# A change to a kernel

A Trainium2 kernel in raw Bass. Each change is traced through the code before it is run; then its result is given, and at the end why.

## The inputs

From the reference program:

~~~python
D_MODEL = 1024
BATCH = 1
SEQ = 2048
DEPTH = 2
DEC_BATCH = 1
DEC_SEQ = 64
PAST_LEN = 1024
CHUNK = 64
N_MIXERS = 2
E_A = D_MODEL
CONV_W = 31
CONV_STATE = CONV_W - 1
E_B = 2 * D_MODEL
H_B = 8
DH_B = E_B // H_B
SGU_CHUNK = 128
EPS = 1e-6
N_A = (DEPTH + 1) // 2
N_B = DEPTH // 2
kernel_name = "chunk_causal_conformer_gmlp_hybrid_step"
_drawn_inputs = setup_inputs
def setup_inputs(seed: int = 0) -> dict:
    key = jax.random.key(seed)
    ks = jax.random.split(key, 20)
    f32 = jnp.float32
    n = jax.random.normal
    return {
        "x_prompt": n(ks[0], (BATCH, SEQ, D_MODEL), f32),
        "x_sample": n(ks[1], (DEC_BATCH, DEC_SEQ, D_MODEL), f32),
        "state_conv": n(ks[2], (N_A, DEC_BATCH, CONV_STATE, E_A), f32) * 0.5,
        "pre_norm_g": 1.0 + 0.02 * n(ks[3], (DEPTH, D_MODEL), f32),
        "post_norm_g": 1.0 + 0.02 * n(ks[4], (DEPTH, D_MODEL), f32),
        "a_w_in": n(ks[5], (N_A, D_MODEL, 3 * E_A), f32) * D_MODEL ** -0.5,
        "a_conv_w": n(ks[6], (N_A, CONV_W, E_A), f32) * CONV_W ** -0.5,
        "a_conv_b": 0.02 * n(ks[7], (N_A, E_A), f32),
        "a_ln_g": 1.0 + 0.02 * n(ks[8], (N_A, E_A), f32),
        "a_ln_b": 0.02 * n(ks[9], (N_A, E_A), f32),
        "a_w_out": n(ks[10], (N_A, E_A, D_MODEL), f32) * E_A ** -0.5,
        "b_w_in": n(ks[11], (N_B, D_MODEL, 3 * E_B), f32) * D_MODEL ** -0.5,
        "b_ln_g": 1.0 + 0.02 * n(ks[12], (N_B, E_B), f32),
        "b_ln_b": 0.02 * n(ks[13], (N_B, E_B), f32),
        "b_w_s": n(ks[14], (N_B, H_B, SGU_CHUNK, SGU_CHUNK), f32) * SGU_CHUNK ** -0.5,
        "b_s_bias": 1.0 + 0.02 * n(ks[15], (N_B, H_B, SGU_CHUNK), f32),
        "b_w_out": n(ks[16], (N_B, E_B, D_MODEL), f32) * E_B ** -0.5,
    }
def setup_inputs(seed=0):
    import zlib
    import numpy as np
    out = dict(_drawn_inputs(seed))
    spreads = {}
    factors = {'post_norm_g': 2.692,
     'a_ln_g': 2.868,
     'a_ln_b': 3.126,
     'b_ln_g': 2.904,
     'b_ln_b': 2.776,
     'b_s_bias': 6.014}
    for name, (base, spread) in spreads.items():
        noise = np.random.default_rng([zlib.crc32(name.encode()), seed]).standard_normal(out[name].shape)
        drawn = base * np.exp(spread * noise) if base else spread * noise
        out[name] = __import__('jax').numpy.asarray(drawn.astype(out[name].dtype))
    for name, factor in factors.items():
        out[name] = (out[name] * factor).astype(out[name].dtype)
    return out
~~~

## The kernel

This version passes the check below. Parts that the changes do not touch are left out, as marked.

~~~python
from contextlib import ExitStack
import concourse.bass as bass
from concourse import mybir
P = 128
D = 1024
EA = 1024
EB = 2048
N_PROMPT, N_SAMPLE = 2048, 64
NT = N_PROMPT + N_SAMPLE
TAPS = 31
EVEN, ODD = 16, 15
HIST = TAPS - 1
GROUPS = 8
KD = D // P
KB = EB // P
JA = EA // P
NTILES = 17
# ... lines 18 to 35 left out
NG = (1, 2)
GW = tuple(t // n for t, n in zip(TH, NG))
# ... lines 38 to 42 left out
SPLITS = (slice(0, 2), slice(2, 5), "B22", "T4")
# ... lines 44 to 51 left out
def rows(t):
    return N_SAMPLE if t == NTILES - 1 else P
# ... lines 54 to 70 left out
def build(nc, x, x_t, wa_in, wa_out, wb_v, wb_uz, wb_out, hist, conv_w, chan_par, pre_g, post_g, b_gb, ws_t, s_bias,
          consts, y_out, conv_out, v_out):
# ... lines 73 to 77 left out
    y_d = nc.dram_tensor("y_scratch", [NTILES, P, KD, P], fp32).ap()
    zs_d = nc.dram_tensor("silu_z_scratch", [NTILES, P, KD, P], fp32).ap()
    x1_d = nc.dram_tensor("x1_scratch", [NT, D], fp32).ap()
    v_d = nc.dram_tensor("v_scratch", [NT, EB], fp32).ap()
    s_d = nc.dram_tensor("s_scratch", [NTILES, P, KB, P], fp32).ap()
    ctx = ExitStack()
    with ctx:
# ... lines 85 to 97 left out
        def sem(name):
            return ctx.enter_context(nc.semaphore(name))
# ... lines 100 to 103 left out
        ss1 = g("ss1", [P, NTILES])
        rn1 = g("rn1", [P, NTILES])
        half_neg = g("half_neg", [P, NTILES])
# ... lines 107 to 116 left out
        r27 = g("r27", [P, 2])
        ss_end = g("ss_end", [P, 1])
        vbs = g("vbs", [P, len(TILES[1]), NQ, 6])
        vmv = g("vmv", [P, NTILES, 2])
        vrs = g("vrs", [P, NTILES])
# ... lines 122 to 133 left out
        Woh = r("Woh", [P, KD, D], f32r)
        wo_at = r.at
        Wol = r("Wol", [P, KD, D], f32r)
        rawo = Region(wo_at, r2_at)("rawo", [P, KD, D])
# ... lines 138 to 152 left out
        for i, (at, end) in enumerate(((r1_at, r2_at), (r2_at, c_at))):
            r = Region(at, end)
            Wbh.append(r(f"Wbh{i}", [P, KD, D], f32r))
            at = r.at
            Wbl.append(r(f"Wbl{i}", [P, KD, D], f32r))
            rawb.append(Region(at, end)(f"rawb{i}", [P, KD, D]))
# ... lines 159 to 168 left out
        xt = [r(f"xt{i}", [P, D]) for i in range(2)] + [rc(f"xt{i}", [P, D]) for i in range(2, 6)]
        xn = [r(f"xn{i}", [P, D]) for i in range(2)]
        xc = [Region(m_at + 8192 + 4096 * i, top)(f"xc{i}", [P, KD, P]) for i in range(2)]
        gpre = r("gpre", [P, D])
# ... lines 173 to 182 left out
        unread = [Region(r2_at + KD * WIDTH[1] * 4 + 4 * D * i, c_at)(f"unread{i}", [P, D]) for i in range(8)]
# ... lines 184 to 186 left out
        for h in range(2):
# ... lines 188 to 197 left out
            o.xn = [r(f"xo{h}{i}", [P, D]) for i in range(2)]
            r = Region(w_at, e_at)
            o.sh.append(r(f"sh{h}1", [P, KD, P], f32r))
            o.x1 = [r(f"x1{h}{i}", [P, D]) for i in range(2)]
            o.t = r(f"to{h}", [P, D])
            if h == 1:
                r = Region(m_at + 3 * KD * P * 4, w_at)
            o.gpost = r(f"gpa{h}", [P, D])
            o.gpre = r(f"gpb{h}", [P, D])
# ... lines 207 to 236 left out
        for h, sums in enumerate(((("S1", r1_at, r1_at + 8192), ("S2", r1_at + 32768, r1_at + 40960),
# ... lines 238 to 241 left out
            for i in range(2):
                for k in range(2):
                    part = (slice(None), slice(k * KH, (k + 1) * KH), slice(i * TH[h], (i + 1) * TH[h]))
# ... lines 245 to 251 left out
        all_k = slice(0, KH)
        SR = [{"S1": [(all_k, at(r1_at + 8192, "S1r0", [P, KH, TH[0]])[:, :, :])],
# ... lines 254 to 256 left out
              {"S1": [(all_k, at(r1_at, "S1r1", [P, KH, TH[1]])[:, :, :])],
               "S2": [(all_k, at(r1_at + 32768, "S2r1", [P, KH, TH[1]])[:, :, :])],
               "S3": [(slice(0, 3), at(r1_at + 41472, "S3ra", [P, 3, TH[1]])[:, :, :]),
                      (slice(3, 4), at(m_at + 10240, "S3rb", [P, 1, TH[1]])[:, :, :])],
# ... lines 261 to 265 left out
        t7b = at(r2_at + 65536, "t7b", [P, D])
# ... lines 267 to 270 left out
        x7 = [at(o, f"x7{i}", [P, D]) for i, o in enumerate((w_at + 16384, w_at + 20480))]
        t7, gpb = at(e_at, "t7", [P, D]), at(e_at + 4096, "gpb", [P, D])
        raw_ahead = [at(e_at + 4096 * i, f"rawa{i}", [P, D]) for i in range(2)]
# ... lines 274 to 276 left out
        PS = ctx.enter_context(nc.psum_tensor("PS", [P, 8, 512], fp32))
        def banks(b, n=2):
            return PS[:, b:b + n, :].rearrange("p b n -> p (b n)")
# ... lines 280 to 300 left out
        o_nr, o_nrm, o_sil, o_sz, o_sh, o_sl, o_main, o_row = (sem(f"o_{n}") for n in
            ("nr", "nrm", "sil", "sz", "sh", "sl", "main", "row"))
        o_sq, o_r2, o_pm, o_post = (sem(f"o_{n}") for n in ("sq", "r2", "pm", "post"))
# ... lines 304 to 314 left out
        u_ldv, u_gb, u_sub, u_vn, u_vom, u_vo, u_add, u_mix, u_mev, u_sst, u_vst = (sem(f"u_{n}") for n in
            ("ldv", "gb", "sub", "vn", "vom", "vo", "add", "mix", "mev", "sst", "vst"))
        q_raw, q_sum, q_copy, q_add, q_s, q_shi, q_slo = (sem(f"q_{n}") for n in
            ("raw", "sum", "copy", "add", "s", "shi", "slo"))
        b_hi, b_lo, b_g = sem("b_hi"), sem("b_lo"), sem("b_g")
        b_lds = [sem(f"b_lds{i}") for i in range(3)]
        b_end = sem("b_end")
# ... lines 322 to 403 left out
        def q_cols(h, part, sub):
            c0 = TH[h] * part + GW[h] * (sub % NG[h])
            return slice(c0, c0 + GW[h])
# ... lines 407 to 437 left out
        def rows_of(dram, t):
            return dram[t * P:t * P + rows(t), :]
        def tiled(dram, h, j):
            full = dram[TILES[h][0]:TILES[h][0] + 8, :, j, :].rearrange("t p n -> p t n")
            return full, dram[NTILES - 1, :, j, 0:N_SAMPLE]
        def oi(t):
            return t if t < 8 else t + 8
        def bi(t):
            return t + 8 if t < 8 else t + NTILES
        def x_loads(slot):
            return sum(1 for t in range(NTILES) if x_slot(t) == slot)
# ... lines 449 to 460 left out
        def s7_before(t):
            return bi(max(u for u in TILES[half_of(t)] if u < t and S7_SLOTS[u] == S7_SLOTS[t])) + 1
# ... lines 463 to 465 left out
        TAIL = NTILES - 1
        def low_half(t):
            return slice(rows(t), 2 * rows(t))
        def b_tile(t):
            return {NTILES - 2: NTILES - 1, NTILES - 1: NTILES - 2}.get(t, t)
        def b_rows(t):
            return rows(b_tile(t))
        def b_pair(t):
            return (0, 4, 2)[(t - TILES[half_of(t)][0]) % 3]
# ... lines 475 to 478 left out
        def _(sp):
            def x_load(t):
# ... lines 481 to 484 left out
                sp.dma_start(xt[x_slot(t)][0:rows(t), :], rows_of(x, t)).then_inc(n1_ld[x_slot(t)], 16)
# ... lines 486 to 515 left out
            def o_load_y(t):
                h = half_of(t)
                if t == TILES[h][0]:
                    sp.wait_ge(a_yst, c_stored(JA * (h + 1) - 1))
                    if h == 0:
                        sp.wait_ge(n1_lo, NTILES)
# ... lines 522 to 525 left out
            def o_load_z(t):
# ... lines 527 to 533 left out
                if t >= TILES[h][0] + 2:
                    sp.wait_ge(o_main, oi(t) - 1)
                sp.dma_start(ob[h].zb[t % 2][:, :, 0:rows(t)], zs_d[t, :, :, 0:rows(t)]).then_inc(o_ldz[t % 2], 16)
            def o_load_x(t):
# ... lines 538 to 541 left out
                sp.dma_start(ob[h].x1[t % 2][0:rows(t), :], rows_of(x, t)).then_inc(o_ldx[t % 2], 16)
            def o_loads(h):
# ... lines 544 to 548 left out
                else:
                    sp.wait_ge(o_main, bi(7) + 1)
                sp.dma_start(ob[h].gpost[:, :], post_g[0:1, :].to_broadcast([P, D])).then_inc(o_g, 16)
                o_load_x(first)
                sp.dma_start(ob[h].gpre[:, :], pre_g[1:2, :].to_broadcast([P, D])).then_inc(o_g2, 16)
# ... lines 554 to 563 left out
            def v_load(h, q):
                s = NQ * h + q
                for k in range(KD):
                    if q == 0 and k % 2 == 0:
                        sp.wait_ge(o_row, 4 * h + k // 2 + 1)
                    if k == 0 and q == 1:
                        sp.wait_ge(o_main, oi(TILES[h][-1]) + 1)
# ... lines 571 to 608 left out
            def vt_load(h, j):
                c0, first = slice(j * P, (j + 1) * P), TILES[h][0]
# ... lines 611 to 635 left out
                if h == 1 and k == 0:
                    sp.wait_ge(u_mm, q_mm(h, "M5", last))
                if h == 1 and k == 6:
                    sp.wait_ge(u_mm, q_mm(h, "M4", last))
                    sp.wait_ge(u_mu, q_gated(h, 1, KB - 1))
                sp.dma_start(b_raw(h, i), wb_out[k * P:(k + 1) * P, :]).then_inc(w_raw[k], 16)
            def s_load(t, part=1):
                h, i = half_of(t), t - TILES[half_of(t)][0]
                ks, done = slice(0, KB), s7_landed(t)[0]
                if in_parts(t) and part == 0:
                    ks = slice(0, EARLY)
                    sp.wait_ge(u_sst, 16 * KB * h + 16 * (h + 1) * EARLY)
                    if t == 1:
                        sp.wait_ge(a_yst, c_stored(NBLK - 1))
                    else:
                        sp.wait_ge(u_mm, q_mm(h, "M6" if i else "M7", SUBS[h] - 1))
                if in_parts(t) and part == 1:
                    ks, done = slice(EARLY, KB), b_ldp
                    sp.wait_ge(u_sst, u_stored(h))
                if i == 2:
                    sp.wait_ge(u_mev, KB * (h + 1))
                    if h == 1:
                        sp.wait_ge(u_vst, 16 * KB)
                if i >= 3:
                    sp.wait_ge(o_main, s7_before(t))
                sp.dma_start(st7[s7_slot(t)][:, ks, 0:b_rows(t)], s_d[b_tile(t), :, ks, 0:b_rows(t)]).then_inc(done, 16)
            def b_load_x(t):
                if t >= 2:
                    sp.wait_ge(b_st[t % 2], 16 * (t // 2))
                sp.dma_start(x7[t % 2][0:b_rows(t), :], rows_of(x1_d, b_tile(t))).then_inc(n1_ld[t % 2], 16)
            def q_stage(h):
                vt_load(h, 0)
                if h == 0:
                    sp.wait_ge(q_slo, s_split(h, "S3"))
                    sbb_load(h)
                for j in range(KB):
                    if j + 1 < KB:
                        for b in ("B12", "B22", "B11", "B21"):
                            q_load(h, b, j + 1)
                        vt_load(h, j + 1)
                    if h == 0:
                        for part in range(3):
                            c_loads(("U", j, part))
            def b_stage(h):
                first, n = TILES[h][0], len(TILES[h])
                if h == 1:
                    wb_load(h, 0)
                s_load(first, 0)
                s_load(first + 1, 0)
                if h == 0:
                    for i in AHEAD:
                        wb_load(h, i)
                for i in range(h, AHEAD[0]):
                    wb_load(h, i)
                if h == 1:
                    for i in AHEAD:
                        wb_load(h, i)
                for i in range(AHEAD[-1] + 1, KB):
                    wb_load(h, i)
                s_load(first, 1)
                s_load(first + 1, 1)
                s_load(first + 2)
                sp.wait_ge(b_lo, KB * h + AHEAD[-1] + 1)
                sp.dma_start(gpb[:, :], post_g[1:2, :].to_broadcast([P, D])).then_inc(b_g, 16)
                b_load_x(first)
                b_load_x(first + 1)
                for i in range(n):
                    for t in s7_next(h, i):
                        s_load(t)
                    if i + 2 < n:
                        b_load_x(first + i + 2)
                    if h == 0 and i == 3:
                        sp.wait_ge(o_main, bi(3) + 1)
                        o_load_y(8)
                        o_load_z(8)
                        o_load_y(9)
                        o_load_y(10)
                if h == 0:
                    for k in range(KD):
# ... lines 715 to 723 stand in the diff
            for t in range(1, 3):
                x_load(t)
            a_load(0)
            for t in range(3, 5):
                x_load(t)
            a_load(1)
            x_load(5)
            a_load(2)
            for t in range(6, 8):
                x_load(t)
            sp.dma_start(par[:, :], chan_par).then_inc(ld_filters, 16)
            sp.dma_start(c_d[:, :, HIST + N_PROMPT:2 * HIST + N_PROMPT], hist).then_inc(ld_hist, 16)
            for t in range(8, 10):
                x_load(t)
                x_turned(t)
            sp.wait_ge(n1_sc, 6)
            sp.dma_start(cw[:, :, :], conv_w).then_inc(ld_filters, 16)
            x_load(10)
            x_load(11)
            x_turned(10)
            for n in range(2 * UNITS_A):
                if n >= 3 and 12 + n < NTILES:
                    x_load(12 + n)
                if n + 3 < 2 * UNITS_A:
                    a_load(n + 3)
                if n < 3:
                    x_load(12 + n)
                if n == 2:
                    c_load(0)
                for t in X_TURNED.get(n, ()):
                    x_turned(t)
                c_loads(("A", n))
                if 25 <= n < 25 + KD:
                    wo_load(0, n - 25)
                if n == 41:
                    o_load_y(0)
                    o_load_z(0)
                    o_load_y(1)
                    o_load_y(2)
            o_loads(0)
            v_stage(0)
            q_stage(0)
            b_stage(0)
            o_loads(1)
            v_stage(1)
            q_stage(1)
            b_stage(1)
        @block.gpsimd
        def _(pool):
            eps_sums = [0]
            def add_eps(src):
                nc.gpsimd.tensor_scalar(src, src, EPS, None, ALU.add).then_inc(p_eps, 1)
                eps_sums[0] += 1
                pool.wait_ge(p_eps, eps_sums[0])
            def rsqrt(src, dst, n, done):
                add_eps(src[0:n])
                nc.gpsimd.tensor_tensor(dst[0:n], src[0:n], half_neg[0:n, 0:1], ALU.pow).then_inc(done, 1)
            def a_low(n):
                pool.wait_ge(a_hi, n + 1)
                pool.wait_ge(a_lo, n)
                nc.gpsimd.tensor_tensor(kp(Wl[n % 3]), kp(raw[n % 3]), kp(Wh[n % 3]).bitcast(fp32), ALU.subtract)\
                    .then_inc(a_lo, 1)
            def a_low_added(n):
                pool.wait_ge(a_hi, a_turned(n))
                nc.gpsimd.dma_start(kp(Wl[n % 3]), wa_in[n % UNITS_A, :, :], accum_op=ALU.add).then_inc(a_lot[n % 3], 16)
            def n1_rsqrt(t):
                pool.wait_ge(n1_sq, t + 1)
                s = slice(t, t + 1)
                rsqrt(ss1[:, s], rn1[:, s], rows(t), n1_r)
            def c_store(b):
                h, j = b // JA, b % JA
                pool.wait_ge(a_prod, a_count(UNITS_A * h + 3 * j + 1, NCH[h] - 1))
                c0 = HIST + ORG[h]
                nc.gpsimd.dma_start(c_d[j, :, c0:c0 + 1024], cs[:, 0:1024]).then_inc(a_cst, 16)
                if h == 1:
                    nc.gpsimd.dma_start(c_d[j, :, PADDED - N_SAMPLE:PADDED], cs[:, 1024:1088]).then_inc(a_cst, 16)
            def z_store(b):
                h, j = b // JA, b % JA
# ... lines 802 to 817 left out
            def o_step(h, i):
                first, n = TILES[h][0], len(TILES[h])
                if 0 <= i - 1 < n:
                    t = first + i - 1
                    pool.wait_ge(o_sq, oi(t) + 1)
# ... lines 823 to 825 left out
                if 0 <= i - 1 < n:
# ... lines 827 to 829 left out
                    nc.gpsimd.dma_start(rows_of(x1_d, t), ob[h].x1[t % 2][0:rows(t), :]).then_inc(o_st[t % 2], 16)
                if h == 0 and 0 <= i < n:
                    y_stores(("O", i))
            def v_stage(h):
# ... lines 834 to 843 left out
                s = slice(first, first + n)
# ... lines 845 to 852 left out
            def q_add_ahead(h, b, j):
# ... lines 854 to 859 left out
                else:
# ... lines 861 to 863 left out
                    one_in, two_in, op = "T3", "B11", ALU.add
# ... lines 865 to 883 left out
            def b_end_rsqrt(t):
                n, s = b_rows(t), slice(t % 2, t % 2 + 1)
                add_eps(ss7[0:n, s])
                pool.wait_ge(o_sq, bi(t) + 2)
                nc.gpsimd.tensor_tensor(ss7[0:n, s], ss7[0:n, s], ss_end[0:n, :], ALU.add).then_inc(p_sum, 1)
                pool.wait_ge(p_sum, 1)
                nc.gpsimd.tensor_tensor(r27[0:n, s], ss7[0:n, s], half_neg[0:n, 0:1], ALU.pow).then_inc(o_r2, 1)
# ... lines 891 to 896 left out
            def b_stage(h):
                for i, t in enumerate(TILES[h]):
                    pool.wait_ge(o_sq, bi(t) + 1)
                    if t == NTILES - 1:
                        b_end_rsqrt(t)
                        continue
                    rsqrt(ss7[:, t % 2:t % 2 + 1], r27[:, t % 2:t % 2 + 1], b_rows(t), o_r2)
                    pool.wait_ge(o_post, bi(t) + 1)
                    nc.gpsimd.dma_start(rows_of(y_out, b_tile(t)), x7[t % 2][0:b_rows(t), :]).then_inc(b_st[t % 2], 16)
# ... lines 906 to 917 left out
            for n in range(2 * UNITS_A):
                h, j, m = unit_a(n)
                for i in (2 * n, 2 * n + 1):
                    if 9 + i < NTILES:
# ... lines 922 to 943 left out
            for s in range(2):
                pool.wait_ge(b_st[s], 16 * len(range(s, NTILES - 1, 2)))
        @block.scalar
        def _(act):
            def square_mean(out, src, acc_out, done):
                nc.scalar.activation(out, src, ACT.Square, scale=D ** -0.5, accum_out=acc_out).then_inc(done, 1)
# ... lines 950 to 968 left out
            def a_chunk(n, c):
# ... lines 970 to 974 left out
                if m == 0:
# ... lines 976 to 978 left out
                    nc.scalar.activation(cs[:, c0:c0 + w], PS[:, p % A_BANKS, 0:w], ACT.Sigmoid).then_inc(a_sig, 1)
                if m == 2:
# ... lines 981 to 983 left out
                    nc.scalar.activation(zc[:, c0:c0 + w], PS[:, p % A_BANKS, 0:w], ACT.Silu).then_inc(a_zs, 1)
# ... lines 985 to 1002 left out
            def o_square(t):
                h, n, s = half_of(t), rows(t), t % 2
                act.wait_ge(o_main, oi(t) + 1)
# ... lines 1006 to 1013 left out
                square_mean(ob[h].xn[s][0:n, :], banks(2 * s)[0:n, :], ss3[0:n, s:s + 1], o_sq)
            def n2_square(t):
                h, n, s = half_of(t), rows(t), t % 2
                act.wait_ge(o_post, oi(t) + 1)
                square_mean(ob[h].xn[s][0:n, :], ob[h].x1[s][0:n, :], ss2[0:n, s:s + 1], n2_sq)
            def o_high(t):
                o, n, s = ob[half_of(t)], rows(t), t % 2
                act.wait_ge(o_sz, t + 1)
                if t >= TILES[half_of(t)][0] + 2:
                    act.wait_ge(o_main, oi(t) - 1)
# ... lines 1024 to 1050 left out
            def v_stage(h):
# ... lines 1052 to 1062 left out
                for q in range(NQ):
                    for i in range(n):
# ... lines 1065 to 1080 left out
                        if first + i == TAIL:
                            nc.scalar.activation(vb[u % 5][0:m, :], PS[low_half(TAIL), v_bank(h, q, i), :], ACT.Copy)\
                                .then_inc(t_copy, 1)
                            act.wait_ge(t_sum, q + 2)
                        nc.scalar.activation(vb[u % 5][0:m, :], PS[0:m, v_bank(h, q, i), :], ACT.Gelu).then_inc(v_gel, 1)
# ... lines 1086 to 1114 left out
            def s_high(h, n, parts=None):
# ... lines 1116 to 1119 left out
                for ks, raw in SR[h][n][parts or slice(None)]:
                    nc.scalar.activation(QAh[h][n][:, ks, :], raw, ACT.Copy).then_inc(q_shi, 1)
            def copy_ab(h, sub):
# ... lines 1123 to 1127 left out
                nc.scalar.activation(PS[:, 1 + sub % 2, 0:GW[h]], PS[:, 0, 0:GW[h]], ACT.Copy).then_inc(q_copy, 1)
            def copy_bc(h, sub):
# ... lines 1130 to 1134 left out
                nc.scalar.activation(PS[:, 3, 0:GW[h]], PS[:, 1 + sub % 2, 0:GW[h]], ACT.Copy).then_inc(q_copy, 1)
            def copy_m7(h, sub):
# ... lines 1137 to 1139 left out
                nc.scalar.activation(m7[h][sub % 2][:, :], PS[:, 4, 0:GW[h]], ACT.Copy).then_inc(q_copy, 1)
            def gelu_11(h, sub):
# ... lines 1142 to 1147 left out
                nc.scalar.activation(gu[h][:, q_cols(h, 0, sub)], PS[:, 0, 0:GW[h]], ACT.Gelu).then_inc(u_gel, 1)
# ... lines 1149 to 1156 left out
            def silu_12(h, sub):
# ... lines 1158 to 1165 left out
                nc.scalar.activation(sz[:, q_cols(h, 0, sub)], PS[:, 3, 0:GW[h]], ACT.Silu).then_inc(u_silu, 1)
            def q_stage(h):
# ... lines 1168 to 1170 left out
                s_high(h, "S3", slice(0, 1))
                if h == 0:
                    copy_ab(h, 0)
                if h == 1:
                    s_high(h, "S3", slice(1, 2))
# ... lines 1176 to 1231 left out
            def t_high(t, part=1):
                h, i = half_of(t), t - TILES[half_of(t)][0]
                ks = slice(0, KB)
                if in_parts(t) and part == 0:
                    ks = slice(0, EARLY)
                    if i == 0:
                        act.wait_ge(u_mm, q_mm(h, ("M5", "M2")[h], SUBS[h] - 1))
                if in_parts(t) and part == 1:
                    ks = slice(EARLY, KB)
# ... lines 1241 to 1243 left out
                if i >= 3:
                    act.wait_ge(o_main, s7_before(t))
                n, s = b_rows(t), s7_slot(t)
                nc.scalar.activation(s7h[s][:, ks, 0:n], st7[s][:, ks, 0:n], ACT.Copy).then_inc(b_sh, 1)
            def b_square(t):
                act.wait_ge(o_main, bi(t) + 1)
                if t > TILES[half_of(t)][0]:
                    act.wait_ge(o_sq, bi(t))
                if t > TILES[half_of(t)][0] + 1:
                    act.wait_ge(o_r2, bi(t) - 1)
                n, s, b = b_rows(t), t % 2, b_pair(t)
                if b_tile(t) == TAIL:
                    nc.scalar.activation(t7b[0:n, :], banks(b)[low_half(TAIL), :], ACT.Copy).then_inc(t_copy, 1)
                    act.wait_ge(t_sum, NQ + 2)
                square_mean(t7b[0:n, :], banks(b)[0:n, :], ss7[0:n, s:s + 1], o_sq)
            def b_end_squares(t):
                n, s, b = b_rows(t), t % 2, b_pair(t)
                act.wait_ge(o_main, bi(t) + 1)
                act.wait_ge(o_sq, bi(t))
                act.wait_ge(o_r2, bi(t) - 1)
                square_mean(t7b[0:n, 0:512], PS[0:n, b, :], ss7[0:n, s:s + 1], o_sq)
                act.wait_ge(o_main, bi(t) + 2)
                square_mean(t7b[0:n, 512:D], PS[0:n, b + 1, :], ss_end[0:n, :], o_sq)
            def b_stage(h):
# ... lines 1268 to 1273 left out
                for i in range(n):
                    t = first + i
                    if t == NTILES - 1:
# ... lines 1277 to 1323 left out
        def _(dve):
            def split_low(out, full, hi, done):
                nc.vector.tensor_tensor(out, full, hi.bitcast(fp32), ALU.subtract).then_inc(done, 1)
            def n1_scale(t):
# ... lines 1328 to 1333 left out
                nc.vector.scalar_tensor_tensor(out=xn[s][0:n, :], in0=xt[x_slot(t)][0:n, :], scalar=rn1[0:n, t:t + 1],
                                               in1=factors[0:n, :], op0=ALU.mult, op1=ALU.mult).then_inc(n1_sc, 1)
            def n1_scale_turned(t):
# ... lines 1337 to 1339 left out
                for k in range(KD):
                    last = nc.vector.scalar_tensor_tensor(out=xc[s][:, k, 0:n], in0=xc[s][:, k, 0:n],
                                                          scalar=par[:, P_PRE + k:P_PRE + k + 1],
                                                          in1=PS[:, 6 + s, 0:n], op0=ALU.mult, op1=ALU.mult)
# ... lines 1344 to 1357 left out
            def conv_step(b, k):
# ... lines 1359 to 1363 left out
                def filtered(out, first, src, w, start):
                    if start:
                        return nc.vector.tensor_scalar(out, src, w, None, ALU.mult)
                    return nc.vector.scalar_tensor_tensor(out=out, in0=src, scalar=w, in1=first, op0=ALU.mult, op1=ALU.add)
                if k == 0:
# ... lines 1369 to 1371 left out
                    ins = nc.vector.tensor_tensor(pair[:, 0:m + ODD], taken(1, m + ODD), taken(2, m + ODD), ALU.add)
# ... lines 1373 to 1380 left out
                if k == AT_Y0:
                    if b >= 1:
                        dve.wait_ge(a_yst, c_stored(b - 1))
                    ins = nc.vector.scalar_tensor_tensor(out=yc[:, 0:2 * m:2], in0=acc[:, 0:m], scalar=bias, in1=q1,
                                                         op0=ALU.add, op1=ALU.add)
                if k == AT_OVER:
                    ins = nc.vector.scalar_tensor_tensor(out=over[:, 0:m], in0=acc[:, 1:m + 1], scalar=bias, in1=q1,
                                                         op0=ALU.subtract, op1=ALU.add)
                if k >= AT_BOTH:
# ... lines 1390 to 1392 left out
                    ins = nc.vector.scalar_tensor_tensor(out=out, in0=pair[:, i:i + m], scalar=w, in1=over[:, 0:m],
                                                         op0=ALU.mult, op1=ALU.subtract if i == 0 else ALU.add)
# ... lines 1395 to 1400 left out
            def a_chunk(n, c):
# ... lines 1402 to 1413 left out
                if m == 1:
                    dve.wait_ge(a_sig, a_count(n - 1, c))
                    dve.wait_ge(a_mm, p + 1)
                    nc.vector.tensor_tensor(cs[:, c0:c0 + w], PS[:, p % A_BANKS, 0:w], cs[:, c0:c0 + w], ALU.mult)\
# ... lines 1418 to 1422 left out
            def o_normal(t):
# ... lines 1424 to 1426 left out
                nc.vector.tensor_tensor(b, b, bc(PS[:, 7, 0:n], n), ALU.mult).then_inc(o_nr, 1)
                dve.wait_ge(o_nr, t + 1)
                nc.vector.tensor_tensor(b, b, bc(PS[:, 7, n:2 * n], n), ALU.subtract).then_inc(o_nrm, 1)
            def o_stats(t, half):
                n = rows(t)
                dve.wait_ge(o_ytr, 2 * t + half + 1)
                nc.vector.bn_stats(bst[0:n, half, :], PS[0:n, 6, :]).then_inc(o_bn, 1)
# ... lines 1434 to 1436 left out
            def o_mean(t):
                n, s = rows(t), slice(t % 2, t % 2 + 1)
                dve.wait_ge(o_rs, t + 1)
                nc.vector.tensor_tensor(rm3[0:n, s], mv[0:n, t % 2, 0:1], rs3[0:n, s], ALU.mult).then_inc(o_rm, 1)
            def tail_sum(out, low, count):
                dve.wait_ge(t_copy, count)
                nc.vector.tensor_tensor(out, out, low, ALU.add).then_inc(t_sum, 1)
            def o_gain(t):
# ... lines 1445 to 1447 left out
                dve.wait_ge(o_sq, oi(t) + 1)
                nc.vector.tensor_tensor(ob[h].t[0:n, :], banks(2 * s)[0:n, :], ob[h].gpost[0:n, :], ALU.mult)\
                    .then_inc(o_pm, 1)
            def o_post_norm(t):
                o, n, s = ob[half_of(t)], rows(t), t % 2
                dve.wait_ge(o_r2, oi(t) + 1)
                dve.wait_ge(o_pm, oi(t) + 1)
                dve.wait_ge(o_ldx[s], 16 * (t // 2 + 1))
                nc.vector.scalar_tensor_tensor(out=o.x1[s][0:n, :], in0=o.t[0:n, :], scalar=r23[0:n, s:s + 1],
                                               in1=o.x1[s][0:n, :], op0=ALU.mult, op1=ALU.add).then_inc(o_post, 1)
            def o_gate(t):
# ... lines 1459 to 1462 left out
                nc.vector.tensor_tensor(b, o.yb[y_slot(t)][:, :, 0:n], b, ALU.mult).then_inc(o_sz, 1)
            def n2_scale(t):
# ... lines 1465 to 1469 left out
                nc.vector.scalar_tensor_tensor(out=o.xn[s][0:n, :], in0=o.x1[s][0:n, :], scalar=rn2[0:n, s:s + 1],
                                               in1=o.gpre[0:n, :], op0=ALU.mult, op1=ALU.mult).then_inc(n2_sc, 1)
# ... lines 1472 to 1515 left out
            def v_stage(h):
# ... lines 1517 to 1533 left out
                for q in range(NQ):
                    for i in range(n):
# ... lines 1536 to 1546 left out
                        if t == TAIL:
                            tail_sum(PS[0:m, v_bank(h, q, i), :], vb[u % 5][0:m, :], q + 2)
# ... lines 1549 to 1555 left out
            def v_norm(j):
                parts = ((P, slice(0, 8), slice(8, 16), 8), (N_SAMPLE, slice(8, 9), slice(16, 17), 1))
# ... lines 1558 to 1565 left out
                for n, ts, of, k in parts:
                    b = vt[0:n, ts, :]
                    nc.vector.tensor_tensor(b, b, vrs[0:n, of].unsqueeze(2).to_broadcast([n, k, P]), ALU.mult)\
# ... lines 1569 to 1573 left out
                nc.vector.tensor_tensor(vo[:, :], vt[0:N_SAMPLE, 8, :], gb[:, 0, :], ALU.mult).then_inc(u_vom, 1)
                dve.wait_ge(u_vom, j + 1)
                nc.vector.tensor_tensor(vo[:, :], vo[:, :], gb[:, 1, :], ALU.add).then_inc(u_vo, 1)
# ... lines 1577 to 1581 left out
            def u_add_bias(h, j):
# ... lines 1583 to 1587 left out
                nc.vector.scalar_tensor_tensor(out=addj[:, :], in0=rsb[:, j // 2, :],
                                               scalar=par[:, P_BB + j:P_BB + j + 1], in1=sbb[:, j // 2, :],
                                               op0=ALU.mult, op1=ALU.add).then_inc(u_add, 1)
            def u_mixed(h, j):
# ... lines 1592 to 1596 left out
                if h == 1:
                    nc.vector.scalar_tensor_tensor(out=m6[:, 1024:1088], in0=PS[:, 5, 0:N_SAMPLE], scalar=g1,
                                                   in1=addj[:, 0:N_SAMPLE], op0=ALU.mult, op1=ALU.add)
                nc.vector.scalar_tensor_tensor(
                    out=m6[:, 0:1024].rearrange("p (a n) -> p a n", n=P),
                    in0=banks(b).rearrange("p (a n) -> p a n", n=P), scalar=g1,
                    in1=addj[:, :].unsqueeze(1).to_broadcast([P, 8, P]), op0=ALU.mult, op1=ALU.add).then_inc(u_mev, 1)
            def q_add_up(h, b, j):
# ... lines 1605 to 1610 left out
                if b == "T2":
# ... lines 1612 to 1615 left out
                    one_in, two_in, op = "T3", "B11", ALU.add
# ... lines 1617 to 1636 left out
            def s_add(h, step):
                n = step[0:2]
                first = {"S1a": ("A21h", "A22h", ALU.add), "S2a": ("S1", "A11h", ALU.subtract),
                         "S3a": ("A11h", "A21h", ALU.subtract), "S4a": ("A12h", "S2h", ALU.subtract)}
                more = {"S1b": ("A21l", ALU.add), "S1c": ("A22l", ALU.add), "S2b": ("A11l", ALU.subtract),
                        "S3b": ("A11l", ALU.add), "S3c": ("A21l", ALU.subtract), "S4b": ("A12l", ALU.add),
# ... lines 1643 to 1714 left out
            def add_22(h, sub):
# ... lines 1716 to 1722 left out
                nc.vector.tensor_tensor(sz[:, q_cols(h, 1, sub)], PS[:, 3, 0:GW[h]], m7[h][sub % 2][:, :], ALU.add)\
                    .then_inc(q_add, 1)
            def add_21(h, sub):
# ... lines 1726 to 1729 left out
                nc.vector.tensor_tensor(gu[h][:, q_cols(h, 1, sub)], PS[:, 1 + sub % 2, 0:GW[h]], m7[h][sub % 2][:, :],
                                        ALU.add).then_inc(q_add, 1)
            def q_gate_u(h, part, j):
                c = slice(part * TH[h], (part + 1) * TH[h])
                dve.wait_ge(u_gel, q_gel(h, ("C11", "C21")[part], q_last(h, j)))
                dve.wait_ge(u_mev, KB * h + j + 1)
                nc.vector.tensor_tensor(m6[:, c], m6[:, c], gu[h][:, c], ALU.mult).then_inc(u_mu, 1)
            def q_gate_z(h, j):
                dve.wait_ge(u_silu, q_silu(h, "C12", q_last(h, j)))
                dve.wait_ge(u_mu, q_gated(h, 1, j))
                c = slice(0, WIDTH[h])
                nc.vector.tensor_tensor(m6[:, c], m6[:, c], sz[:, c], ALU.mult).then_inc(u_mz, 1)
            def q_stage(h):
                first, last = TILES[h][0], SUBS[h] - 1
                s_low(h, "S3")
                if h == 0:
                    s_add(h, "S4a")
                    dve.wait_ge(v_rs, 1)
                    nc.vector.scalar_tensor_tensor(out=vneg[:, :], in0=vmv[:, 0:8, 0], scalar=-1.0, in1=vrs[:, 0:8],
                                                   op0=ALU.mult, op1=ALU.mult).then_inc(v_neg, 1)
# ... lines 1750 to 1752 left out
                    s_add(h, "S4b")
                u_sums(h)
                if h == 0:
                    q_low(h, "B22", 0)
                    q_low(h, "T4", 0)
                    q_add_up(h, "T3", 1)
                    q_add_up(h, "T2", 1)
                    q_low(h, SPLITS[0], 1)
                    s_add(h, "S4c")
                s_low(h, "S4")
                if h == 1:
                    q_low(h, "B22", 0)
                    q_low(h, "T4", 0)
                for j in range(KB):
                    if j > 0:
                        p = q_last(h, j - 1)
                        if h == 1:
                            u_mixed(h, j - 1)
                        add_22(h, p)
                        q_add_up(h, "T1", j)
                        q_add_up(h, "T4", j)
                        if h == 0:
                            u_mixed(h, j - 1)
                        q_low(h, SPLITS[1], j)
                        q_gate_u(h, 0, j - 1)
                    fill(("U", j, 0) if h == 0 else None)
                    fill(("U", j, 1) if h == 0 else None)
                    if j > 0:
                        add_21(h, p)
                        q_low(h, "B22", j)
                        q_low(h, "T4", j)
                    if h == 0:
                        u_add_bias(h, j)
                        if 0 < j < KB - 1:
                            q_low(h, SPLITS[0], j + 1)
                    if j > 0:
                        q_gate_u(h, 1, j - 1)
                        q_gate_z(h, j - 1)
                    fill(("U", j, 2) if h == 0 else None)
                    if h == 1:
                        add_22(h, 2 * j)
                        v_norm(j)
                        u_add_bias(h, j)
                        add_21(h, 2 * j)
                        if j + 1 < KB:
                            q_low(h, SPLITS[0], j + 1)
                if h == 1:
                    b_low(h, 0)
                add_22(h, last)
                if h == 0:
                    t_low(first + 1, 0)
                t_low(first, 0)
                if h == 0:
                    b_low(h, 0)
                    b_low(h, 1)
                u_mixed(h, KB - 1)
                for i in range(1 if h == 1 else 2, 4):
                    b_low(h, i)
                if h == 1:
                    t_low(first + 1, 0)
                q_gate_u(h, 0, KB - 1)
                add_21(h, last)
                q_gate_u(h, 1, KB - 1)
                q_gate_z(h, KB - 1)
            def b_low(h, i):
                k = K_ORDER[h][i]
                dve.wait_ge(b_hi, KB * h + i + 1)
                split_low(Wbl[k // 8][:, k % 8, :], b_raw(h, i), Wbh[k // 8][:, k % 8, :], b_lo)
            def t_low(t, part=1):
                dve.wait_ge(b_sh, b_split(t, part))
                i, n = s7_slot(t), b_rows(t)
                ks = slice(0, KB)
                if in_parts(t):
                    ks = (slice(0, EARLY), slice(EARLY, KB))[part]
                low = s7h[i][:, ks, low_half(TAIL)] if b_tile(t) == TAIL else s7l[i][:, ks, 0:n]
                split_low(low, st7[i][:, ks, 0:n], s7h[i][:, ks, 0:n], b_sl)
            def b_gain(t):
                n = b_rows(t)
                if b_tile(t) == TAIL:
# ... lines 1832 to 1846 stand in the diff
                    b_low(h, i)
                t_low(first, 1)
                t_low(first + 1, 1)
                t_low(first + 2)
                dve.wait_ge(b_g, 16 * (h + 1))
                dve.wait_ge(b_lo, KB * (h + 1))
                for i in range(n):
                    t = first + i
                    if h == 0 and i == n - 1:
                        for k in range(KD):
                            wo_low(1, k)
                    b_gain(t)
                    b_post_norm(t)
                    for u in s7_next(h, i):
                        t_low(u)
                    if h == 0 and 4 <= i < 7:
                        o_step(1, i - 7)
            nc.vector.memset(vmv[:, :, :], 0.0).then_inc(c_pad, 1)
            n1_scale(0)
            n1_scale(1)
            a_low(0)
            for t in range(8):
                n1_low(t)
                if t + 2 < TURNED:
                    n1_scale(t + 2)
            for i, n in ((0, HIST), (CONV_W[0] + HIST, 2), (CONV_W[1] + HIST, 2)):
                nc.vector.memset(cp[:, i:i + n], 0.0).then_inc(c_pad, 1)
            dve.wait_ge(ld_filters, 32)
            nc.vector.tensor_tensor(cg[:, :, :], cw[:, :, 0:2 * ODD:2], cw[:, :, 1:2 * ODD:2], ALU.add).then_inc(c_pad, 1)
            dve.wait_ge(c_pad, 5)
            for n, c in a_order:
                a_chunk(n, c)
                if c == NCH[1] - 1 and 43 <= n < 46:
                    o_step(0, n - 46)
            for i in range(len(TILES[0])):
                o_step(0, i)
            v_stage(0)
            q_stage(0)
            b_stage(0)
            for i in range(len(TILES[1])):
                o_step(1, i)
            v_stage(1)
            q_stage(1)
            b_stage(1)
        @block.tensor
        def _(pe):
            def three(out, wh, wl, xh, xl, start, stop, seeded=False):
                nc.tensor.matmul(out, wh, xh, start=start, stop=False, skip_group_check=seeded)
                nc.tensor.matmul(out, wh, xl, start=False, stop=False, skip_group_check=seeded)
                return nc.tensor.matmul(out, wl, xh, start=False, stop=stop, skip_group_check=seeded)
            def pair(out, x, wh, wl, start, stop):
                nc.tensor.matmul(out, x, wh, start=start, stop=False)
                return nc.tensor.matmul(out, x, wl, start=False, stop=stop)
            def n1_transpose(t):
                n = rows(t)
                pe.wait_ge(n1_sc, t + 1)
                if t >= 2:
                    pe.wait_ge(n1_lo, t - 1)
                b = 4 if t % 2 else 6
                for k in range(KD):
                    last = nc.tensor.transpose(banks(b)[:, k * P:k * P + n], xn[t % 2][0:n, k * P:(k + 1) * P],
                                               ident[0:n, 0:n])
                last.then_inc(n1_tr, 1)
            def n1_spread(t):
                n = rows(t)
                pe.wait_ge(n1_r, t + 1)
                if t < TURNED + 2:
                    pe.wait_ge(n1_lo, TURNED - 1)
                else:
                    pe.wait_ge(n1_sc, t - 1)
                nc.tensor.transpose(PS[:, 6 + t % 2, 0:n], rn1[0:n, t:t + 1].to_broadcast([n, P]), ident[0:n, 0:n])\
                    .then_inc(n1_tr, 1)
            def a_first_chunk():
                for half in range(2):
                    pe.wait_ge(n1_lo, 2 * (half + 1))
                    cols = slice(256 * half, 256 * (half + 1))
                    for k in range(KD):
                        last = three(PS[:, 0, cols], Wh[0][:, k, :], Wl[0][:, k, :], HAh[0][:, k, cols],
                                     HAl[0][:, k, cols], k == 0, k == KD - 1, seeded=True)
# ... lines 1926 to 1930 left out
            def a_chunk(n, c):
# ... lines 1932 to 1946 left out
                if n == UNITS_A and c == 0:
                    pe.wait_ge(n1_lo, NTILES)
                if (n, c) == (0, 0):
                    last = a_first_chunk()
                else:
                    for k in range(KD):
                        last = three(PS[:, p % A_BANKS, 0:w], Wh[s][:, k, :], Wl[s][:, k, :], HAh[h][:, k, c0:c0 + w],
# ... lines 1954 to 1957 left out
            def o_transpose(t, half):
# ... lines 1959 to 1961 left out
                if t == 0 and half == 0:
                    pe.wait_ge(n1_lo, NTILES)
# ... lines 1964 to 1967 left out
                for k in range(4):
                    last = nc.tensor.transpose(PS[0:n, 6, k * P:(k + 1) * P], y[:, 4 * half + k, 0:n], ident)
                last.then_inc(o_ytr, 1)
            def o_spread(t):
# ... lines 1972 to 1975 left out
                for i, column in enumerate((rs3, rm3)):
                    last = nc.tensor.transpose(PS[:, 7, i * n:(i + 1) * n], column[0:n, s:s + 1].to_broadcast([n, P]),
                                               ident[0:n, 0:n])
                last.then_inc(o_bc, 1)
            def n2_transpose(t):
# ... lines 1981 to 1985 left out
                if t == 8:
                    pe.wait_ge(o_pm, bi(7) + 1)
# ... lines 1988 to 1991 left out
            def o_ready(t):
# ... lines 1993 to 1997 left out
                if i >= 2:
                    pe.wait_ge(o_pm, oi(t) - 1)
                elif h == 1:
                    pe.wait_ge(o_pm, bi(6 - i) + 1)
# ... lines 2002 to 2005 left out
            def o_product(t, c, k):
                o, n, s = ob[half_of(t)], rows(t), t % 2
                if t == TAIL:
                    return pair(PS[:, 2 * s + c, :], o.sh[s][:, k, :], Woh[:, k, 512 * c:512 * (c + 1)],
                                Wol[:, k, 512 * c:512 * (c + 1)], k == 0, k == KD - 1)
                return three(PS[0:n, 2 * s + c, :], o.sh[s][:, k, 0:n], o.sl[s][:, k, 0:n],
                             Woh[:, k, 512 * c:512 * (c + 1)], Wol[:, k, 512 * c:512 * (c + 1)], k == 0, k == KD - 1)
            def o_stage(h):
                first, n = TILES[h][0], len(TILES[h])
                for i in range(n - 1):
# ... lines 2016 to 2036 left out
                    last.then_inc(o_main, 1)
# ... lines 2038 to 2048 left out
                last.then_inc(o_main, 1)
            def v_free(h, q, i):
# ... lines 2051 to 2061 left out
                else:
                    t = last if last % 2 == b // 2 else last - 1
                    pe.wait_ge(o_pm, oi(t) + 1)
            def v_product(h, q, i, k):
                t = TILES[h][i]
                s, n = (NQ * h + q) % 2, rows(t)
                if t == TAIL:
                    return pair(PS[:, v_bank(h, q, i), :], HBpair[:, k, :], Vh[s][:, k, :],
                                Vl[s][:, k, :], k == 0, k == KD - 1)
                return three(PS[0:n, v_bank(h, q, i), :], in_half(HBh[h], t)[:, k, :], in_half(HBl[h], t)[:, k, :],
# ... lines 2072 to 2097 left out
            def u_row_sums(h):
                pe.wait_ge(u_mask, h + 1)
                for i in range(2):
                    pe.wait_ge(v_gel, v_last(h, MIX + i))
                    last = nc.tensor.matmul(PS[:, MIX + i, :], one.to_broadcast([P, P]), kp(wst[:, 4 * i:4 * (i + 1), :]),
                                            start=True, stop=True)
                last.then_inc(u_rsmm, 1)
            def u_mixing(h, j):
# ... lines 2106 to 2111 left out
                for i in range(8):
                    last = nc.tensor.matmul(PS[:, MIX + i // 4, i % 4 * P:(i % 4 + 1) * P], vt[:, i, :],
                                            wst[:, j // 2, :], start=True, stop=True)
                if h == 1:
                    if j == 0:
                        pe.wait_ge(u_rest, 1)
                    last = nc.tensor.matmul(PS[:, 5, 0:N_SAMPLE], vt[:, 8, :], wst[:, j // 2, 0:N_SAMPLE],
                                            start=True, stop=True)
                last.then_inc(u_mix, 1)
            def q_product(h, m, sub):
# ... lines 2122 to 2144 left out
                cols = slice(GW[h] * (sub % NG[h]), GW[h] * (sub % NG[h] + 1))
                for k in range(KH):
                    w = slice(k * P, (k + 1) * P)
# ... lines 2148 to 2151 left out
                    last = three(PS[:, bank, 0:GW[h]], wh, wl, QAh[h][a][:, k, cols], QAl[h][a][:, k, cols],
# ... lines 2153 to 2162 left out
            def b_row(t, i, c):
                h, s, n = half_of(t), s7_slot(t), b_rows(t)
                k = K_ORDER[h][i]
                if b_tile(t) == TAIL:
                    return pair(PS[:, b_pair(t) + c, :], s7h[s][:, k, :], Wbh[k // 8][:, k % 8, 512 * c:512 * (c + 1)],
                                Wbl[k // 8][:, k % 8, 512 * c:512 * (c + 1)], i == 0, i == KB - 1)
                return three(PS[0:n, b_pair(t) + c, :], s7h[s][:, k, 0:n], s7l[s][:, k, 0:n],
                             Wbh[k // 8][:, k % 8, 512 * c:512 * (c + 1)],
                             Wbl[k // 8][:, k % 8, 512 * c:512 * (c + 1)], i == 0, i == KB - 1)
            def b_first_tiles(h):
# ... lines 2173 to 2175 left out
                for t, i in order:
# ... lines 2177 to 2191 left out
                    if i == KB - 1:
                        last.then_inc(o_main, 1)
            def b_stage(h):
                first, n = TILES[h][0], len(TILES[h])
                b_first_tiles(h)
                for i in range(2, n):
# ... lines 2198 to 2202 left out
                    else:
                        pe.wait_ge(o_pm, bi(t) - 2)
# ... lines 2205 to 2207 left out
                    for c in range(2):
# ... lines 2209 to 2217 left out
                        if t == NTILES - 1 and c == 0:
                            last.then_inc(o_main, 1)
                    last.then_inc(o_main, 1)
            def b_last_tile(t):
# ... lines 2222 to 2233 left out
                last.then_inc(o_main, 1)
            pe.wait_ge(c_neg, 2)
            pe.wait_ge(n1_g, 16)
            for c in range(2):
                last = nc.tensor.matmul(PS[:, 2 + c, :], ones_row[:, :], gpre[0:1, 512 * c:512 * (c + 1)],
                                        start=True, stop=True)
            last.then_inc(n1_g, 1)
            def warm(count):
                for i in range(count):
                    nc.tensor.matmul(PS[:, 1, 0:P], ident, ident, start=True, stop=True)
# ... lines 2244 to 2269 left out
def kernel(x_prompt, x_sample, state_conv, pre_norm_g, post_norm_g, a_w_in, a_conv_w, a_conv_b, a_ln_g, a_ln_b,
# ... lines 2271 to 2284 left out
    turned = np.zeros((NTILES * P, D), np.float32)
    turned[0:NT] = tokens
    turned = turned.reshape(NTILES, P, KD, P).transpose(0, 3, 2, 1)[TURNED:]
# ... lines 2288 to 2307 left out
    outs = {"y_out": (NT, D), "conv_out": (P, JA, 2, HIST), "v_out": (N_SAMPLE, EB)}
# ... lines 2309 to 2322 left out
~~~

## The check

Each version is built for the chip and then run in the instruction-level simulator with its race detector on. The run must end, and the outputs must be finite and agree with the reference within bounds. A version can fail by a data race, a semaphore race, a deadlock, NaN or inf, wrong values, a read of memory that it has not written, or a refusal by the build. The simulator fills memory that was never written with NaN and refuses most reads of bytes that still belong to an earlier tile.

## Change 1, to the kernel above

~~~diff
--- before.py
+++ after.py
@@ -715,9 +715,11 @@
                         wo_load(1, k)
                 else:
                     t = NTILES - 1
-                    sp.wait_ge(o_post, bi(t) + 1)
-                    sp.dma_start(rows_of(y_out, b_tile(t)), x7[t % 2][0:b_rows(t), :]).then_inc(b_end, 16)
-                    sp.wait_ge(b_end, 16)
+                    for c in range(2):
+                        cols = slice(512 * c, 512 * (c + 1))
+                        sp.wait_ge(o_post, bi(t) + 1 + c)
+                        sp.dma_start(rows_of(y_out, b_tile(t))[:, cols], x7[t % 2][0:b_rows(t), cols]).then_inc(b_end, 16)
+                    sp.wait_ge(b_end, 32)
             x_load(0)
             sp.dma_start(con[:, :], consts).then_inc(ld_con, 16)
             sp.dma_start(gpre[0:1, :], pre_g[0:1, :]).then_inc(n1_g, 16)
@@ -1832,15 +1834,23 @@
                     tail_sum(banks(b_pair(t))[0:n, :], t7b[0:n, :], NQ + 2)
                 if t > 0:
                     dve.wait_ge(o_post, bi(t))
-                dve.wait_ge(o_sq, bi(t) + (2 if t == NTILES - 1 else 1))
+                if t == NTILES - 1:
+                    for c in range(2):
+                        cols = slice(512 * c, 512 * (c + 1))
+                        dve.wait_ge(o_sq, bi(t) + 1 + c)
+                        nc.vector.tensor_tensor(t7[0:n, cols], PS[0:n, b_pair(t) + c, :], gpb[0:n, cols], ALU.mult)\
+                            .then_inc(o_pm, 1)
+                    return
+                dve.wait_ge(o_sq, bi(t) + 1)
                 nc.vector.tensor_tensor(t7[0:n, :], banks(b_pair(t))[0:n, :], gpb[0:n, :], ALU.mult).then_inc(o_pm, 1)
             def b_post_norm(t):
                 n, s = b_rows(t), t % 2
                 dve.wait_ge(o_r2, bi(t) + 1)
-                dve.wait_ge(o_pm, bi(t) + 1)
+                dve.wait_ge(o_pm, bi(t) + (2 if t == NTILES - 1 else 1))
                 dve.wait_ge(n1_ld[s], 16 * (x_loads(s) + t // 2 + 1))
-                nc.vector.scalar_tensor_tensor(out=x7[s][0:n, :], in0=t7[0:n, :], scalar=r27[0:n, s:s + 1],
-                                               in1=x7[s][0:n, :], op0=ALU.mult, op1=ALU.add).then_inc(o_post, 1)
+                for cols in (slice(0, 512), slice(512, D)) if t == NTILES - 1 else (slice(0, D),):
+                    nc.vector.scalar_tensor_tensor(out=x7[s][0:n, cols], in0=t7[0:n, cols], scalar=r27[0:n, s:s + 1],
+                                                   in1=x7[s][0:n, cols], op0=ALU.mult, op1=ALU.add).then_inc(o_post, 1)
             def b_stage(h):
                 first, n = TILES[h][0], len(TILES[h])
                 for i in range(4, KB):
~~~

### Trace

1. The hunks in order.
 - SP, `b_stage`, `h == 1` branch: one `y_out` DMA becomes two of 512 columns. The waits on `o_post` are `bi(t)+1` and `bi(t)+2`, and the final `b_end` wait goes from 16 to 32.
 - Vector, `b_gain`: for `t == NTILES - 1`, one product over `banks(b_pair(t))` becomes two over single banks. They wait on `o_sq` at `bi(t)+1` and `bi(t)+2`, each increments `o_pm`, and the function returns. Other tiles keep `bi(t)+1`.
 - Vector, `b_post_norm`: for the last tile the `o_pm` wait becomes `bi(t)+2`, and the op becomes two column halves of `x7[s]`, each incrementing `o_post`.

2. Numbers of the last tile. `t = 16`, `bi(16) = 16 + 17 = 33`, `s = 0`. `b_tile(16) = 15`, so `b_rows(16) = rows(15) = 128`. `b_pair(16) = (0, 4, 2)[(16 - 8) % 3]`; 8 % 3 = 2, so it is 2 and the banks are 2 and 3. The tile before, `t = 15`, is the tail (`b_tile(15) = 16`, 64 rows) on banks 4 and 5. Tile 14 is on banks 0 and 1.

3. Do the counts stand at 33 when the last tile begins? `oi` gives 0..7 for tiles 0..7, `bi` gives 8..15, `oi` gives 16..24 for tiles 8..16, and `bi` gives 25..32 for tiles 8..15. That is 33 earlier tile visits with one increment each of `o_sq`, `o_pm` and `o_post`. The changed branches ask for `t == NTILES - 1` in functions of the B stage only. `o_gain` and `o_post_norm`, which also see `t = 16`, are separate and still add one each. The bases are therefore 33, 33 and 33.

4. `o_sq` producer. `b_end_squares(16)` does `square_mean(..., PS[0:n, b, :], ...)`, which takes `o_sq` to 34. It then waits `o_main` at 35 and squares `PS[0:n, b + 1, :]`, which takes it to 35. The vector waits are `33 + 1 + 0 = 34` and `33 + 1 + 1 = 35`. Both are reachable, and each threshold is met by exactly one increment of one engine.

5. Is bank 2 finished when the first product reads it? The old wait of 35 covered both banks through Scalar. The new wait of 34 covers Scalar's square of bank 2 only, which itself follows `act.wait_ge(o_main, bi(t) + 1)`. On TensorE, `if t == NTILES - 1 and c == 0: last.then_inc(o_main, 1)` puts that increment on the last matmul printed for `c == 0`. Lines 2209 to 2217 and the body of `b_last_tile` are left out. The pre-existing square of bank 2 takes its data at the same `o_main` count, so of TensorE's matmuls the new read needs nothing that this read did not already need. The chain is matmul completion, square completion, product.

6. Who else touches the banks while the first product runs? TensorE may be writing bank 3, and Scalar may be squaring bank 3. The new access is `PS[0:n, b_pair(t) + c, :]` with `c = 0`, which is bank 2 only. The Trainium skill's page "PSUM — Partial Sum Buffer" says that collisions are per bank × quadrant and that different banks run clean. For `c = 1`, `o_sq >= 35` follows the completion of Scalar's square of bank 3, and that square follows the final `o_main`. No conflict appears in either half.

7. Operands of the products. `t7[0:128, cols]` is [128, 512] fp32 in SBUF, `PS[0:128, 2 + c, :]` is [128, 512], and `gpb[0:128, cols]` is [128, 512]. There is one PSUM input, one SBUF input and an SBUF output, all starting at partition 0. `gpb` is loaded under `dve.wait_ge(b_g, 16 * (h + 1))`, which precedes the tile loop.

8. Could `t7` be overwritten while tile 15's post norm still reads it? The kept lines `if t > 0: dve.wait_ge(o_post, bi(t))` stand before the new branch. They ask for `o_post >= 33`, which is tile 15's completion.

9. Does the early `return` skip something needed? After it the old function had only the single product. Control goes back to `b_post_norm(t)` in the loop. `t = 16` also takes no `tail_sum`, since `b_tile(16)` is 15 and not `TAIL`; the tail's sum stays with `t = 15`.

10. `b_post_norm(16)`. It waits `o_r2 >= 34`. Pool's `b_end_rsqrt` increments `o_r2` once after both squares (`o_sq` at `bi(t) + 2 = 35`), giving 34. It waits `o_pm >= 35`, which the two products supply; with 34 the second half would have been exposed, and it is not. For `n1_ld[0]` the count `16 * (x_loads(0) + 8 + 1)` is unchanged. The first op writes `x7[0][:, 0:512]` and the second writes `[:, 512:1024]`. Each reads in place only its own half, plus `t7[0:n, cols]` and `r27[:, 0:1]`, so the two ops share no written byte. Increments take `o_post` to 34 and then 35; the PSUM page calls VectorE's queue strict FIFO, and both increments ride on engine instructions.

11. For ordinary tiles such as `t = 12` the column tuple is `(slice(0, D),)`. That is one op over the same 1024 columns with `o_post` to `bi(12) + 1 = 30`, and `o_pm` is waited at 30. For `t = 0`, `bi = 8` gives 9. Nothing shifts for them.

12. Does an extra increment mislead another waiter? The additions come after count 33 of `o_post` and of `o_pm`, at the last B tile. TensorE's printed waits `o_pm, bi(t) - 2`, `bi(7) + 1`, `oi(t) + 1` and the like are all at or below 33. Pool's `o_post` wait is skipped for 16 by `continue`, and its closing waits use `b_st`. Some waits are in left-out lines; a threshold from before is still reached, because counts only grow, and no printed line waits on them after this tile.

13. The stores. For `c = 0`, SP waits `o_post >= 34`, so columns 0..511 are complete. The DMA reads `x7[0][0:128, 0:512]` while Vector may still write columns 512..1023, which are other bytes. For `c = 1`, SP waits 35 and reads 512..1023. Destinations are rows 1920..2047 of `y_out`, in the same column halves. `rows_of(...)` yields an access pattern [128, 1024], and the further slice gives [128, 512] on both sides, each row a contiguous run of 2048 bytes. No later line writes `x7[0]`.

14. Two DMAs in flight share `b_end`. The page "DMA: Bandwidth & Descriptors" warns that an intermediate count on a shared semaphore does not show which transfer landed. Here the only wait is `sp.wait_ge(b_end, 32)`, the full sum, which cannot be met until both have landed in full. No printed line waits on `b_end` at 16 any more.

15. Can the tail hang? SP's last waits depend on Vector, and Vector's depend on Scalar (`o_sq`), Pool (`o_r2`) and loads issued earlier by SP (`b_load_x(16)`, issued at `i = 6`). None depends on SP's two `y_out` stores, so there is no cycle. All thresholds (34, 35, 32) equal produced totals.

16. Weighing. No fault was found. The riskiest new access is the first product's read of bank 2 while bank 3 is still being filled and squared; it is closed by `dve.wait_ge(o_sq, bi(t) + 1 + c)` with the one-bank operand. What remains is the unseen TensorE order inside the last tile, which Scalar's existing read already relies on. The forecast is that the version passes with unchanged values.

Verdict before the run: it passes the check (chance of passing: 94 in 100).

### Result

The version passed the check.

## Why change 1 passed

A near version failed with a data race:

~~~text
PsumBankConflict: PSUM bank conflict (core 0): Activation READ(PS) and the earlier DVE READ(PS) both use PSUM bank 2, partitions 0-31, and nothing orders them: the earlier instruction is DVE instruction #2017 and engine Activation is only synchronized with DVE instructions through #2014.
Prior Instruction I-9806 : DVE TensorTensor wait:S[o_main]>=34 out=[dt.float32@t7_233_set:[[1024, 128], [1, 512]]] in=[dt.float32@PS_set+1024:[[4096, 128], [1, 512]], dt.float32@gpb_234_set:[[1024, 128], [1, 512]]] op=AluOpType.mult  update:S[o_pm]++1
[cut]
~~~

From that version to this one:

~~~diff
--- before.py
+++ after.py
@@ -1838,5 +1838,5 @@
                     for c in range(2):
                         cols = slice(512 * c, 512 * (c + 1))
-                        dve.wait_ge(o_main, bi(t) + 1 + c)
+                        dve.wait_ge(o_sq, bi(t) + 1 + c)
                         nc.vector.tensor_tensor(t7[0:n, cols], PS[0:n, b_pair(t) + c, :], gpb[0:n, cols], ALU.mult)\
                             .then_inc(o_pm, 1)
~~~

The last tile sits on banks 2 and 3, since `b_pair(16)` is `(0, 4, 2)[8 % 3]`, and Scalar squares each bank before Vector multiplies it. The easiest break was the first product's read of bank 2.

In the near version Vector waited with `dve.wait_ge(o_main, bi(t) + 1 + c)`, which is 34 for `c == 0`. Scalar's first square in `b_end_squares` waits `o_main` at the same 34. One matmul completion released both readers, and neither waited for the other.

The message names bank 2, a Vector product waiting `S[o_main]>=34` with output `t7` columns 0..511, and an unordered Activation read. That read is likely `square_mean(t7b[0:n, 0:512], PS[0:n, b, :], ...)`; the message does not print the instruction.

This version waits `dve.wait_ge(o_sq, bi(t) + 1 + c)`. Count 34 rides on the completed square of bank 2 and count 35 on that of bank 3, so each product follows the square of its own bank. The products carry one-bank operands, so bank 3's square may overlap the first product.

The rule is in the message and in the Trainium skill's PSUM page: two engines in one bank and quadrant must be ordered, reads against reads included.

On a chip. No chip run of this version is shown, and a pass in the simulator leaves that open.

The trace in hindsight. The forecast was right. Steps 5 and 6 decided it: the first product follows the square of bank 2 by `o_sq >= 34`, the second follows that of bank 3 by 35, and the two banks are separate. Recounted: base 33 for all three counters, banks 2 and 3, `o_pm` and `o_post` at 35, `b_end` at 32. Step 5 leaned on TensorE lines left out of `b_stage` and `b_last_tile`, and step 12 on unseen waiters; the pass settles both for the simulator. The near run confirms the risk ranked first in step 16, although the trace did not spell out that a matmul count alone would leave two readers unordered.

To carry over. When a PSUM read is split per bank to start earlier and another engine reads that same bank, check for each part that one of the two reads is ordered after the completion of the other, because a matmul count that both wait for releases both readers together.
